# A change to a kernel

A Trainium2 kernel in Tile. Each change is traced through the code before it is run; then its result is given, and at the end why.

## The inputs

From the reference program:

~~~python
D_MODEL = 1024
BATCH = 1
SEQ = 256
DEPTH = 4
GRID_W = 64
CTX_LEN = 256
N_MIXERS = 3
D_FF = 4 * D_MODEL
RMS_EPS = 1e-6
ROPE_BASE = 10000.0
Q_BLOCK = 128
FOURIER_GROUPS = 4
DIFF_HEADS = D_MODEL // 128
DIFF_HEAD_DIM = D_MODEL // (2 * DIFF_HEADS)
DIFF_V_DIM = 2 * DIFF_HEAD_DIM
MLA_HEADS = 16
MLA_NOPE_DIM = 64
MLA_ROPE_DIM = 32
MLA_V_DIM = 64
MLA_Q_RANK = 256
MLA_KV_RANK = 128
MLA_DOWN = MLA_Q_RANK + MLA_KV_RANK + MLA_ROPE_DIM
N_FOURIER = (DEPTH + 2) // 3
N_DIFF = (DEPTH + 1) // 3
N_MLA = DEPTH // 3
DEPTH_2 = 1
N_META = 16
MIX_WIDTH = D_MODEL
POOL_WIDTH = MIX_WIDTH // 2
POOL_WINDOWS = (2, 4, 8, 16)
N_POOL_GROUPS = 4
POOL_GROUP = POOL_WIDTH // N_POOL_GROUPS
GLA_HEADS = 4
GLA_VDIM = MIX_WIDTH - POOL_WIDTH
GLA_HEAD_V = GLA_VDIM // GLA_HEADS
GLA_KDIM = GLA_VDIM // 2
GLA_HEAD_K = GLA_KDIM // GLA_HEADS
GATE_RANK = 16
GATE_NORMALIZER = 16.0
CHUNK = 64
N_GROUPS = 4
EXPERTS_PER_GROUP = 4
N_EXPERTS = N_GROUPS * EXPERTS_PER_GROUP
EPS = 1e-6
def setup_inputs(seed=0):
    out = dict(first_inputs(seed))
    for name, value in second_inputs(seed + 1).items():
        if name != "x":
            out[name + "_2"] = value
    return out
def setup_inputs(seed=0):
    import zlib
    import numpy as np
    out = dict(_drawn_inputs(seed))
    spreads = {}
    factors = {'diff_lambda_q1': 7.6,
     'diff_subln_g': 3.131,
     'mla_q_norm_g': 8.0,
     'mla_kv_norm_g': 8.0,
     'b_router_group_2': 21.829,
     'b_router_expert_2': 4.819}
    for name, (base, spread) in spreads.items():
        noise = np.random.default_rng([zlib.crc32(name.encode()), seed]).standard_normal(out[name].shape)
        drawn = base * np.exp(spread * noise) if base else spread * noise
        out[name] = __import__('jax').numpy.asarray(drawn.astype(out[name].dtype))
    for name, factor in factors.items():
        out[name] = (out[name] * factor).astype(out[name].dtype)
    return out
~~~

## The kernel

This version passes the check below. Parts that the changes do not touch are left out, as marked.

~~~python
import math
from collections import deque
from contextlib import ExitStack
from itertools import chain
import numpy as np
import concourse.bass as bass
import concourse.tile as tile
from concourse import mybir
from concourse.masks import make_identity
F32 = mybir.dt.float32
F32R = mybir.dt.float32r
I32 = mybir.dt.int32
# ... lines 13 to 16 left out
P = 128
D = 1024
NT = D // P
LAT = 256
TOK = 512
FF = 4096
EPS = 1e-6
UC = 1024
BANKS = {"a": 3, "b": 2, "w": 3}
# ... lines 26 to 32 stand in the diff
LAM_INIT = 0.8 - 0.6 * math.exp(-0.3 * 1)
CHUNK_ENDS = (15, 79, 143, 207, 271)
ALL = (0, 1, 2, 3, 4)
def _rows(w, kt):
    n = w.shape[1]
    return w.reshape(kt, P, n).transpose(1, 0, 2).reshape(P, kt * n)
def _cols(v):
    v = v.reshape(v.shape[:-1] + (v.shape[-1] // P, P))
# ... lines 41 to 47 left out
def _weight_units(stages):
    u = []
    def mt(name, layer, m, n=P, kt=8, c0=None):
        c0 = m * P if c0 is None else c0
        u.append((kt * n, lambda i: _rows(i[name][layer][:, c0:c0 + n], kt)))
    def mlp(l):
# ... lines 54 to 56 left out
        def b(c):
            for q in range(4):
                u.append((UC, lambda i, q=q: _rows(
# ... lines 60 to 65 left out
    for l in stages:
# ... lines 67 to 70 left out
        if KINDS[l] == "fourier":
            idx = _fourier_rows()
            for m in range(8):
                u.append((UC, lambda i, m=m, j=j: _rows(i["fourier_w"][j][idx, m * P:(m + 1) * P], 8)))
        elif KINDS[l] == "diff":
            for h in range(8):
                for s in range(2):
                    mt("diff_w_qkv", j, s * 8 + h)
                if h % 2:
                    for z in range(2):
                        u.append((UC, lambda i, j=j, c0=(15 + h) * P, z=z: _rows(
                            i["diff_w_qkv"][j][z * 512:(z + 1) * 512, c0:c0 + 256], 4)))
            for m in range(8):
                mt("diff_w_o", j, m)
        else:
            for m in range(3):
                mt("mla_w_down", j, m)
            u.append((512, lambda i: _rows(_rope_pair(i["mla_w_down"][0][:, 384:416])[:, np.arange(64) ^ 32], 8)))
            for q in range(4):
                u.append((UC, lambda i, q=q: _rows(_mla_q(i["mla_w_uq"][0], q), 2)))
                u.append((512, lambda i, q=q: _mla_kv(i["mla_w_ukv"][0], q)))
# ... lines 92 to 107 left out
def second_units(u, mt):
    mt("w_in_2", 0, None, 16, c0=2048)
    for m in (8, 9, 10, 11, 0, 1, 6, 7, 4, 5, 2, 3):
        mt("w_in_2", 0, m)
    u.append((512, lambda i: i["pool_w_2"][0].transpose(1, 0, 2).reshape(P, 512)))
    for m in (12, 13, 14, 15):
        mt("w_in_2", 0, m)
    for c in (0, 512):
        for q in range(4):
            u.append((UC, lambda i, c=c, q=q: _rows(i["w_out_2"][0][q * 256:(q + 1) * 256, c:c + 512], 2)))
    for e in range(16):
        for q in range(4):
            u.append((UC, lambda i, e=e, q=q: _rows(np.concatenate(
                [i[n][0, e][q * 256:(q + 1) * 256] for n in ("w_expert_gate_2", "w_expert_up_2")], axis=1), 2)))
        for q in range(2):
            u.append((UC, lambda i, e=e, q=q: i["w_expert_down_2"][0, e][q * P:(q + 1) * P]))
# ... lines 124 to 134 left out
def _tables():
# ... lines 136 to 140 left out
    s0 = sin[:, :P].copy()
# ... lines 142 to 158 left out
    causal = (i[:, None] <= i[None, :]) & (i[:, None] // 64 == i[None, :] // 64)
    t["iota"] = np.tile(np.arange(1, P + 1, dtype=np.float32)[None], (P, 1))
    t["upto"] = (i[:, None] <= i[None, :]).astype(np.float32)
    t["causal"] = causal.astype(np.int32)
    return t
def prepare(i, stages=ALL):
    a = dict(_tables())
# ... lines 166 to 172 stand in the diff
    a["g_last"] = _cols(np.stack([i["final_g"], i["norm_mix_w_2"][0]]))
    a["four_b"] = _cols(i["fourier_b"])
    lam = np.stack([i["diff_lambda_q1"][0], i["diff_lambda_q2"][0],
                    i["diff_lambda_k1"][0], i["diff_lambda_k2"][0]])
    a["lam"] = np.broadcast_to(lam[None], (P, 4, 64))
    a["subln"] = i["diff_subln_g"][0][:, None]
    a["g_q"] = _cols(i["mla_q_norm_g"][0])
# ... lines 180 to 186 left out
    a["g_ffn"] = np.broadcast_to(i["norm_ffn_w_2"][0][None], (P, D))
    a["g_ffnT"] = _cols(i["norm_ffn_w_2"][0])
    a["router"] = _rows(np.concatenate([i["w_router_group_2"][0], i["w_router_expert_2"][0]], axis=1), 8)
    a["g_out"] = np.broadcast_to(i["final_norm_w_2"][None], (P, D))
    a["route_b"] = np.broadcast_to(rb[None], (P, 20))
    units = _weight_units(stages)
    ws = np.zeros((len(units), P, UC), np.float32)
    for n, (c, make) in enumerate(units):
        ws[n, :, :c] = make(i)
    a["ws"] = ws.reshape(-1, UC)
# ... lines 197 to 199 left out
class Weights:
# ... lines 201 to 209 left out
    def load(s):
        while s.loaded < len(s.widths) and s.loaded < s.done + RAW_BUFS + len(s.more):
            u = s.loaded
            k = (u - s.start) % (RAW_BUFS + len(s.more)) - RAW_BUFS
            if k < 0:
                s.raw[u] = s.b.fix.tile([P, UC], F32, name=f"raw{u}", tag="raw", bufs=RAW_BUFS)
            else:
                s.raw[u] = s.more[k]
            w = s.widths[u]
            step = 512 if s.more and u == s.start else w
            for c in range(0, w, step):
                s.b.nc.sync.dma_start(s.raw[u][:, c:c + step], s.b.a["ws"][bass.ds(s.rows[u], P), c:c + step])
            s.loaded += 1
    def piece(s):
# ... lines 224 to 226 left out
        if s.part == 0:
            s.hl[u] = tuple(s.b.fix.tile([P, UC], F32R, name=f"{n}{u}", tag=n, bufs=HL_BUFS)
# ... lines 229 to 235 left out
        if s.part * step >= w:
# ... lines 237 to 239 left out
            s.load()
        return True
    def tick(s, n=3):
        for _ in range(n):
# ... lines 244 to 252 left out
        for _ in range(n):
            del s.hl[s.freed]
            s.freed += 1
class Builder:
    def __init__(s, ctx, tc, a, out, stages, dump):
        s.ctx, s.tc, s.nc, s.a, s.out, s.dump = ctx, tc, tc.nc, a, out, dump
        nc = s.nc
        s.fix = ctx.enter_context(tc.tile_pool(name="fix", bufs=1))
        s.ps = ctx.enter_context(tc.tile_pool(name="ps", bufs=1, space=PSUM))
        s.stages = stages
        s.cond = s.const("cond", [P, 8, 2])
        widths = [c for c, _ in _weight_units(stages)]
        s.w = Weights(s, widths[:len(widths) - EXPERT_UNITS] if 4 in stages else widths)
        s.x = s.fix.tile([P, NT, TOK], F32, name="x")
        if stages[0] > 0:
            for ct in range(NT):
                nc.sync.dma_start(s.x[:, ct, :], a["x0"][:, ct * TOK:(ct + 1) * TOK])
        if stages[0] > 0:
            for n, shape in (("mod_b", [P, 4, 48]), ("g_mix", [P, 4, NT]), ("g_mlp", [P, 4, NT]), ("g_last", [P, 2, NT])):
                setattr(s, n, s.const(n, shape))
        s.ident = s.fix.tile([P, P], F32, name="ident")
        make_identity(nc, s.ident)
        s.ones = s.fix.tile([P, 32], F32, name="ones")
        nc.vector.memset(s.ones, 1.0)
        t = s.fix.tile([P, TOK], F32, name="thirty", tag="tmp", bufs=4)
        nc.vector.memset(t, 1.0 / 32)
        s.thirty_r = s.fix.tile([P, P], F32R, name="thirty_r")
        nc.vector.tensor_copy(s.thirty_r, t[:, :P])
        s.eps = s.fix.tile([P, 1], F32, name="eps")
        nc.vector.memset(s.eps, EPS)
# ... lines 283 to 295 stand in the diff
        v = t
        if len(shape) == 3:
            v = t.rearrange("p a b -> p (a b)")
        src = s.a[name]
        if len(src.shape) == 3:
            src = src.rearrange("p a b -> p (a b)")
        s.nc.sync.dma_start(v, src)
        return t
    def bank(s, name, tag):
        return s.ps.tile([P, TOK], F32, name=name, tag=tag, bufs=BANKS[tag])
    def split(s, src, hi, lo):
        s.nc.scalar.copy(hi, src)
# ... lines 308 to 316 left out
    def streams(s, n):
        return [(r, slice(r * LAT, (r + 1) * LAT)) for r in range(n // LAT)]
    def sq_acc(s, src, q=0):
        n = src.shape[-1]
        k, acc, last = s.acc.get(q, (0, None, None))
        tag, bufs = ("acc", 2) if k == 0 else ("sq", 3)
        new = s.fix.tile([P, SEQ2], F32, name="sq", tag=tag, bufs=bufs)[:, :n]
        s.nc.scalar.activation(new, src, AF.Square)
        if k == 0:
            acc = new
        elif k < NT - 1:
            s.added = s.nc.vector.tensor_add(acc, acc, new).ins
        else:
            last = new
        s.acc[q] = (k + 1, acc, last)
        if s.scale is not None:
            hi, lo, a = s.hhi[:, k, LAT:TOK], s.hlo[:, k, LAT:TOK], s.scale[:, k, 0:1]
            s.nc.scalar.activation(hi, src, AF.Copy, scale=a)
            s.behind.append((lo, src, a, hi.bitcast(F32)))
            if k < 5 or k > 5:
                with ExitStack() as ctx:
                    if k > 5:
                        ctx.enter_context(s.tc.issue_after(s.added))
# ... lines 340 to 342 left out
    def col_rsqrt(s, accs, n, ch, name, tag="b"):
# ... lines 344 to 346 left out
        for t, k in toks:
            for i, acc in enumerate(accs):
                nc.tensor.matmul(st[:k, 2 * t:2 * t + 2], acc[:, t * P:t * P + k], s.ones[:, 0:2],
# ... lines 350 to 356 left out
    def row_rsqrt(s, accs, n, ch, name, tag="b"):
        rs = s.col_rsqrt(accs, n, ch, name, tag)
        r = s.bank(f"r_{name}", tag)
        for t in range((n + P - 1) // P):
            k = min(P, n - t * P)
            s.nc.tensor.matmul(r[:, t * P:t * P + k], rs[:k, t:t + 1].to_broadcast([k, P]), s.ident[:k, :k],
                               start=True, stop=True)
        return r
    def rsqrt(s, out, src, scale, eps=None):
# ... lines 366 to 368 left out
        if eps is None:
            root = nc.scalar.activation(q, src, AF.Sqrt, bias=s.eps[:p], scale=scale)
            nc.vector.tensor_scalar(v, src, scale, EPS, op0=ALU.mult, op1=ALU.add)
        else:
            nc.vector.scalar_tensor_tensor(v, src, scale, eps, op0=ALU.mult, op1=ALU.add)
# ... lines 374 to 377 left out
        return root.ins, nc.vector.scalar_tensor_tensor(out, v, 1.5, q, op0=ALU.add, op1=ALU.mult).ins
    def rstd(s, n, name, q=0):
        _, acc, last = s.acc.pop(q)
        return s.row_rsqrt([acc, last], n, D, name)
    def norm_h(s, q, a, b, name):
# ... lines 383 to 385 left out
        for ct in range(NT):
# ... lines 387 to 390 left out
            nc.vector.scalar_tensor_tensor(lo, u, b[:, ct, q:q + 1], hi.bitcast(F32), op0=ALU.add, op1=ALU.subtract)
    def norm_mix(s, l):
        return lambda q: s.norm_h(q, s.amod[l][:, 0], s.modt[l][:, 0:8], f"mix{l}")
    def norm_mlp(s, l):
        return lambda q: s.norm_h(q, s.amod[l][:, 1], s.modt[l][:, 24:32], f"mlp{l}")
    def late_mix(s, l):
        b = s.fix.tile([P, NT, 2], F32, name="fb32", tag="fb32")
        s.fb = tuple(s.fix.tile([P, NT, 2], F32R, name=f"fb{q}", tag=f"fb{q}") for q in range(2))
        s.nc.vector.memset(b, 0.0)
        s.nc.vector.tensor_scalar(b[:, :, 0], s.modt[l][:, 0:8, 0], 16.0, None, op0=ALU.mult)
        s.split(b, *s.fb)
        s.scale = s.amod[l][:, 0]
        def after(q):
            _, acc, last = s.acc.pop(q)
            s.scale, s.late = None, s.col_rsqrt([acc, last], LAT, D, f"mix{l}{q}")
        return after
    def late_norm(s, l):
        b = s.modt[l][:, 24:32, 0:1].to_broadcast([P, NT, 2])
        s.split(b, s.hhi[:, :, TOK:], s.hlo[:, :, TOK:])
        s.scale = s.amod[l][:, 1]
        def after(q):
            s.scale, s.late = None, s.rstd(LAT, f"mlp{l}{q}", q)
        return after
    def mod_steps(s, l, pool, parts=((0, 1), (2, 3), (4, 5)), bufs=4):
        nc = s.nc
        raws, order = deque(), deque((c, kt) for part in parts for kt in range(NT) for c in part)
        def load():
# ... lines 418 to 424 stand in the diff
        for part in parts:
            m = len(part)
            n = m * LAT
            ps = s.bank(f"mod{l}_{part[0]}", "a")
            for kt in range(NT):
                ws = [raws.popleft() for _ in part]
                for j in range(4):
                    nc.tensor.matmul(ps[32 * j:32 * j + 32, :n], s.csilu[:, 2 * kt:2 * kt + 32], ws[j * m // 4][:, j * n % UC:j * n % UC + n],
                                     start=kt == 0, stop=kt == NT - 1, skip_group_check=True)
                for _ in part:
                    load()
                yield
            sb = s.fix.tile([P, TOK], F32, name=f"modsb{l}_{part[0]}", tag="tmp", bufs=4)
            nc.scalar.copy(sb[:, :n], ps[:, :n])
            yield
            s.mod_rows(l, part[0], m, sb)
            yield
    def mod_tiles(s, l):
        if l not in s.modt:
            s.modt[l] = s.fix.tile([P, 48, 2], F32, name=f"modt{l}", tag="modt", bufs=3)
            s.amod[l] = s.fix.tile([P, 2, NT, 2], F32, name=f"amod{l}", tag="amod", bufs=3)
    def mod_rows(s, l, c, m, sb):
        nc = s.nc
        tp = s.bank(f"modtp{l}_{c}", "b")
        for q in range(2 * m):
            nc.tensor.transpose(tp[:, q * P:(q + 1) * P], sb[:, q * P:(q + 1) * P], s.ident)
        v = tp[:, :m * LAT].rearrange("p (q j x) -> p j q x", q=2 * m, j=4)
        ct = slice(8 * c, 8 * c + 8 * m)
        nc.vector.tensor_add(s.modt[l][:, ct].rearrange("p (j q) x -> p j q x", j=4), v[:, :, :, 0:2],
                             s.mod_b[:, l, ct].rearrange("p (j q) -> p j q", j=4).unsqueeze(3).to_broadcast([P, 4, 2 * m, 2]))
        for k, g in ((1, s.g_mix), (4, s.g_mlp)):
# ... lines 456 to 500 stand in the diff
            s.nc.vector.scalar_tensor_tensor(s.x[:, ct, c], ps[:, c], gates[:, ct, q:q + 1], s.x[:, ct, c],
                                             op0=ALU.mult, op1=ALU.add)
            if stats:
                s.sq_acc(s.x[:, ct, c], q)
                if stats == "last":
                    s.gain_last(ct)
    def gain_last(s, ct):
        v, hi, lo = s.x[:, ct, LAT:], s.hhi[:, ct, META:SEQ2], s.hlo[:, ct, META:SEQ2]
        s.nc.scalar.activation(v, s.x[:, ct, :LAT], AF.Copy, scale=s.g_last[:, 0, ct:ct + 1])
        s.sq_acc(v, 1)
        g = s.g_last[:, 1, ct:ct + 1]
        s.nc.scalar.activation(hi, v, AF.Copy, scale=g)
        s.nc.vector.scalar_tensor_tensor(lo, v, g, hi.bitcast(F32), op0=ALU.mult, op1=ALU.subtract)
    def gemm_k8(s, n, evac, mts=8, head=3, tail=0, src=None, after=None, late=False, together=False, w=None):
        hi, lo = src or (s.hhi, s.hlo)
        streams, w = s.streams(n), w or n
# ... lines 517 to 519 left out
        if head:
            us = [s.w.take() for _ in range(head)]
            pss = [s.bank(f"gk{m}", "wwwaa"[m]) for m in range(head)]
            cols = [slice(0, w)] if late or together or n == LAT else [c for _, c in streams]
            for c in cols:
                for k in range(NT):
                    for m in range(head):
                        part(pss[m], us[m], c, [k])
                        if c is cols[-1] and k == NT - 1:
                            s.w.free()
                            evac(m, pss[m], streams)
# ... lines 531 to 533 left out
        for m in range(head, mts - tail):
# ... lines 535 to 537 left out
            evac(m, ps, streams)
            s.w.tick()
        if tail:
            us = [s.w.take() for _ in range(tail)]
            for q, c in streams:
                for z, u in enumerate(us):
# ... lines 544 to 546 left out
                    if q == len(streams) - 1:
                        s.w.free()
                    evac(m, ps, [(q, c)])
                    if q == len(streams) - 1:
# ... lines 551 to 555 left out
    def mlp(s, l, n, filler, after):
        nc = s.nc
        gates = s.modt[l][:, 40:48]
        streams = s.streams(n)
        with s.tc.tile_pool(name=f"mlp{l}", bufs=1) as ph:
            fill = filler(ph)
# ... lines 562 to 568 left out
            def up(c):
                hid[c] = tuple(ph.tile([P, 4, n], F32R, name=f"hid{q}_{c}", tag=f"hid{q}", bufs=2)
                               for q in range(2))
                def evac(m, ps, _):
                    r = s.fix.tile([P, TOK], F32, name="relu", tag="tmp", bufs=4)
                    if n == LAT:
                        add = ph.tile([P, 1], F32, name="add", tag="add", bufs=2)
                        nc.vector.tensor_copy(add, ps[:, n:n + 1])
                        nc.vector.tensor_mul(r[:, :n], ps[:, :n], rms)
                        nc.scalar.activation(r[:, :n], r[:, :n], AF.Relu, bias=add)
                    else:
                        nc.scalar.activation(r[:, :n], ps[:, :n], AF.Relu)
                    q = s.fix.tile([P, TOK], F32, name="relu2", tag="tmp", bufs=4)
                    nc.scalar.activation(q[:, :n], r[:, :n], AF.Square)
                    s.anchors = nc.scalar.copy(hid[c][0][:, m], q[:, :n]).ins, nc.vector.tensor_sub(
# ... lines 584 to 590 left out
            def down(c):
                hl = hid.pop(c)
                for z in range(4):
                    u = s.w.take()
                    for m in range(2):
# ... lines 596 to 599 left out
                        s.residual(2 * z + m, ps, gates, streams, stats=c == 7 and ("last" if l == 3 else True))
# ... lines 601 to 603 left out
            def last_down(c):
                hl = hid.pop(c)
                us = [s.w.take() for _ in range(4)]
                for q, cols in streams:
# ... lines 608 to 628 left out
            else:
                if l == 3:
                    s.meta_tokens()
                elif l + 1 in s.stages:
# ... lines 633 to 638 left out
    def biased(s, gb, gates):
        def evac(ct, ps, streams):
            for q, c in streams:
                t = s.fix.tile([P, LAT], F32, name="y", tag="u", bufs=3)
                s.nc.scalar.activation(t, ps[:, c], AF.Identity, bias=gb[:, ct, q:q + 1], scale=gates[:, ct, q:q + 1])
# ... lines 644 to 646 left out
    def fourier_tables(s, ph):
        m1 = s.const("m1", [P, 3], ph)
        fb = s.const("four_b", [P, 2, NT], ph)
        tabs = []
        for name, w, u in (("dft_ch", 384, 258), ("dft_seq", 512, 512)):
            raw = ph.tile([P, 1024], F32, name=f"raw_{name}", tag="rawtab", bufs=1)
            s.nc.sync.dma_start(raw[:, :2 * w], s.a[name])
            tabs.append([ph.tile([P, 2, u], F32R, name=f"{name}{q}") for q in range(2)])
            s.split(raw[:, :2 * w].rearrange("p (k c) -> p k c", k=2)[:, :, :u], *tabs[-1])
        s.tables = m1, fb, *tabs
    def fourier(s, l, n, fill):
        nc, j = s.nc, l // 3
        modt = s.modt[l]
        with s.tc.tile_pool(name=f"four{l}", bufs=1) as ph:
            m1, fb, (chh, chl), (sqh, sql) = s.tables
            gb = ph.tile([P, NT, 2], F32, name="gb")
# ... lines 663 to 666 left out
            def stage1(g):
# ... lines 668 to 670 left out
                for t in range(nt):
# ... lines 672 to 675 left out
                    s.anchors = nc.scalar.activation(hi[:, t], ps[:, :258], AF.Copy, scale=r).ins, \
# ... lines 677 to 679 left out
            def stage2(g):
                hi, lo = ab.pop(g)
                pp, pq = s.bank(f"p{g}", "w"), s.bank(f"q{g}", "w")
                def shift(ps, f):
                    s.mm(ps, [(chh[:, k, f], chl[:, k, f], s.fb[0][:, 2 * g + k], s.fb[1][:, 2 * g + k])
# ... lines 685 to 697 left out
                nc.scalar.copy(sp, pp[:, :n])
                nc.scalar.copy(sq, pq[:, :n])
                for k, (src, sc, other) in enumerate(((sq, 1, pp), (sp, 0, pq))):
                    f = s.fix.tile([P, TOK], F32, name="f", tag="tmp", bufs=4)
                    nc.vector.scalar_tensor_tensor(f[:, :n], src, m1[:, sc:sc + 1], other[:, :n],
                                                   op0=ALU.mult, op1=ALU.add)
                    s.split(f[:, :n], fhi[:, 2 * g + k], flo[:, 2 * g + k])
            stage1(0)
            for g in range(4):
                if g + 1 < 4:
                    stage1(g + 1)
                stage2(g)
                with s.tc.issue_after(s.anchors[0]), s.tc.issue_after(s.anchors[1]):
# ... lines 711 to 717 stand in the diff
        H = P + 1
        with s.tc.tile_pool(name="first", bufs=1) as ph:
            xt = ph.tile([P, 4, D], F32, name="xt", tag="big")
            for q in range(4):
                nc.sync.dma_start(xt[:, q], s.a["x0"][:, q * D:(q + 1) * D])
            tabs = {}
            for name, w in (("dft_half", 516), ("dft_ch", 768)):
                raw = ph.tile([P, 768], F32, name=f"raw_{name}", tag="rawtab")[:, :w]
# ... lines 726 to 730 left out
            fb = s.const("four_b", [P, 2, NT], ph)
            s.mod_b = s.const("mod_b", [P, 4, 48])
            s.g_mix = s.const("g_mix", [P, 4, NT])
            s.g_mlp = s.const("g_mlp", [P, 4, NT])
            s.g_last = s.const("g_last", [P, 2, NT])
            fill = s.mod_steps(0, ph, ((0, 1), (2,), (3, 4)))
# ... lines 737 to 739 left out
            for t in range(4):
                for z in range(2):
                    q = s.fix.tile([P, TOK], F32, name="sq", tag="tmp", bufs=4)
                    nc.scalar.activation(q, xt[:, t, z * TOK:(z + 1) * TOK], AF.Square,
                                         accum_out=(ss if z == 0 else rs)[:, t:t + 1])
# ... lines 745 to 748 left out
                s.rsqrt(rs[:, c], ss[:, c], 1.0 / D)
                for u in (t - 1, t):
                    for z in range(2):
                        c = slice(z * TOK, (z + 1) * TOK)
                        q = s.fix.tile([P, TOK], F32, name="xn", tag="tmp", bufs=4)
                        nc.vector.tensor_scalar(q, xt[:, u, c], rs[:, u:u + 1], None, op0=ALU.mult)
                        s.split(q, s.hhi[:, 2 * u + z, :TOK], s.hlo[:, 2 * u + z, :TOK])
            for ct in range(NT):
                tp = s.bank(f"xT{ct}", "b")
                for t in range(4):
                    nc.tensor.transpose(tp[:, t * P:(t + 1) * P], xt[:, t, ct * P:(ct + 1) * P], s.ident)
# ... lines 760 to 762 left out
            for ct in range(NT):
                z, c = ct // 4, slice(ct % 4 * P, (ct % 4 + 1) * P)
                for r in range(2):
# ... lines 766 to 768 left out
                    nc.scalar.copy(F[:, ct, r], ps[:, :W])
                next(fill)
            next(fill)
            with s.tc.issue_after(s.mod_dma.ins):
                s.w.load()
            modt = s.modt[0]
            Fm = [ph.tile([P, NT, 2, W], F32R, name=f"Fm{z}") for z in range(2)]
            b16 = ph.tile([P, NT, 2], F32, name="b16")
            nc.vector.tensor_scalar(b16, modt[:, 0:8], 16.0, None, op0=ALU.mult)
            c0 = ph.tile([P, NT, 2], F32, name="c0")
            nc.vector.tensor_mul(c0, F[:, :, :, 0], s.amod[0][:, 0])
            nc.vector.tensor_add(c0, c0, b16)
            s.split(c0, Fm[0][:, :, :, 0], Fm[1][:, :, :, 0])
            for ct in range(NT):
                for r in range(2):
                    hi, lo, v = (t[:, ct, r, 1:] for t in (*Fm, F))
                    a = s.amod[0][:, 0, ct, r:r + 1]
                    nc.scalar.activation(hi, v, AF.Copy, scale=a)
# ... lines 787 to 789 left out
            for g in range(4):
# ... lines 791 to 803 left out
                nc.scalar.activation(sp, vp, AF.Copy, scale=m1[:, 0:1])
                nc.scalar.copy(sq, vq)
                nc.scalar.copy(rp[:, :, 0:P - 1], vp[:, :, P - 1:0:-1])
                nc.scalar.activation(rsp[:, :, 0:P - 1], vp[:, :, P - 1:0:-1], AF.Copy, scale=m1[:, 0:1])
                on_act = nc.scalar.copy(rq[:, :, 0:P - 1], vq[:, :, P - 1:0:-1]).ins
                fa, fb_ = (s.fix.tile([P, 2, LAT], F32, name=n, tag="tmp", bufs=4) for n in ("fa", "fb"))
                stt = nc.vector.scalar_tensor_tensor
                m = slice(0, P - 1)
                stt(fa[:, :, 0:H], sq, m1[:, 1:2], vp, op0=ALU.mult, op1=ALU.add)
                nc.vector.tensor_add(fb_[:, :, 0:H], sp, vq)
                stt(fa[:, :, H:], rq[:, :, m], m1[:, 0:1], rp[:, :, m], op0=ALU.mult, op1=ALU.add)
                on_dve = stt(fb_[:, :, H:], rq[:, :, m], m1[:, 2:3], rsp[:, :, m], op0=ALU.mult, op1=ALU.add).ins
                for k, v in enumerate((fa, fb_)):
                    s.split(v.rearrange("p r k -> p (r k)"), s.hhi[:, 2 * g + k, :TOK], s.hlo[:, 2 * g + k, :TOK])
                with s.tc.issue_after(on_act), s.tc.issue_after(on_dve):
                    s.w.tick([1, 2, 2, 2][g])
                with s.tc.issue_after(last.ins):
                    for _ in range([1, 1, 2, 2][g]):
                        next(fill)
            gb = ph.tile([P, NT, 2], F32, name="gb")
            nc.vector.tensor_mul(gb, modt[:, 16:24, :], fb[:, 0, :].unsqueeze(2).to_broadcast([P, NT, 2]))
            biased = s.biased(gb, modt[:, 16:24])
# ... lines 826 to 831 left out
    def diff(s, l, n, fill):
        nc = s.nc
        for _ in fill:
            pass
        modt = s.modt[l]
        with s.tc.tile_pool(name="diff", bufs=1) as ph:
# ... lines 838 to 845 left out
            nc.vector.tensor_scalar(lam[:, 2:3], lam[:, 2:3], -LAM_INIT, None, op0=ALU.add)
# ... lines 847 to 852 left out
            scale = 64 ** -0.5
# ... lines 854 to 859 left out
            def project_first():
                us = [s.w.take() for _ in range(2)]
                pss = [s.bank(f"pj0{q}", "w") for q in range(2)]
                for q, c in s.streams(TOK):
# ... lines 864 to 869 left out
            def project(h, which, ps=None):
# ... lines 871 to 876 left out
                r = s.fix.tile([P, TOK], F32, name="pr", tag="tmp", bufs=4)
                if which == 0:
                    nc.scalar.activation(r, ps, AF.Copy, scale=scale)
                else:
                    nc.scalar.copy(r, ps)
# ... lines 882 to 892 left out
                for m, (a, b) in enumerate((halves, halves[::-1])):
                    nc.scalar.copy(hi[a, m], r[a])
                    nc.vector.tensor_sub(lo[a, m] if which else hi[b, m], r[a], hi[a, m].bitcast(F32))
                    if which:
                        nc.scalar.copy(hi[b, m], r[a])
# ... lines 898 to 914 left out
            def softmax(h, qt):
# ... lines 916 to 921 left out
                for m in range(2):
# ... lines 923 to 929 left out
                    e.append(ph.tile([P, nq, nk], F32, name=f"e{m}", tag=f"e{m}", bufs=2 - m))
                    for z in range(nq):
                        nc.scalar.activation(e[m][:, z], v[:, z], AF.Exp, bias=st[:, 0, m, z:z + 1],
                                             accum_out=st[:, 1, m, z:z + 1])
# ... lines 934 to 1047 left out
    def mla(s, l, n, fill):
        nc = s.nc
        for _ in fill:
            pass
        modt = s.modt[l]
        with s.tc.tile_pool(name="mla", bufs=1) as ph:
# ... lines 1054 to 1056 left out
            scale = 96 ** -0.5
# ... lines 1058 to 1222 left out
    def meta_tokens(s):
# ... lines 1224 to 1226 left out
        acc = meta[:, 3 * P:3 * P + META]
# ... lines 1228 to 1236 left out
    def mix_second(s, ph, h, g, r_ffn):
# ... lines 1238 to 1253 left out
        root, _ = s.rsqrt(rs[:, 2:4], v[:, 0:2], 1.0 / D)
        s.anchors = root, nc.vector.tensor_mul(rs[:, 2:4], rs[:, 2:4], rs[:, 0:2]).ins
# ... lines 1256 to 1269 left out
        with s.tc.tile_pool(name="mixers", bufs=1) as mx:
            s.mixers(mx, turned)
        return s.out_second(h, g, r_ffn)
    def out_second(s, h, g, rs):
# ... lines 1274 to 1277 left out
        def finish(t, z, ps):
# ... lines 1279 to 1285 left out
            acc = ss[:, 2 * z + t:2 * z + t + 1]
# ... lines 1287 to 1332 left out
    def ffn_second(s, mo, h, rs, lg, n, later):
# ... lines 1334 to 1339 left out
        for z, t, v in halves:
            j = s.fix.tile([P, TOK], F32, name="sqr", tag="tmp", bufs=4)
            acc = ss[:, 2 * z + t:2 * z + t + 1]
# ... lines 1343 to 1353 left out
    def mixers(s, mx, turned):
# ... lines 1355 to 1357 left out
        gb = s.const("gate_b", [P, 2], mx)
# ... lines 1359 to 1367 left out
        ps = s.bank("glr", "w")
# ... lines 1369 to 1378 left out
        def gates():
# ... lines 1380 to 1396 left out
            for i in range(2):
                c0 = 0
                for c, c1 in enumerate(CHUNK_ENDS[:4]):
                    nc.scalar.activation(ke[:, i, c0:c1 + 1], b[:, i, c0:c1 + 1], AF.Exp, scale=-1.0 / 16,
                                         bias=bl[:, i, c:c + 1])
                    c0 = c1 + 1
# ... lines 1403 to 1452 left out
        kt = new([P, 2, LAT], "kt")
# ... lines 1454 to 1514 left out
        for h in range(4):
            q = s.fix.tile([P, TOK], F32, name="osq", tag="tmp", bufs=4)
            nc.scalar.activation(q[:, :LAT], o[:, h], AF.Square)
            nc.tensor.matmul(ss[32 * h:32 * h + 32, :LAT], s.ones, q[:, :LAT], start=True, stop=True,
                             skip_group_check=True)
# ... lines 1520 to 1529 left out
            t = s.fix.tile([P, TOK], F32, name="py", tag="tmp", bufs=4)
# ... lines 1531 to 1551 left out
        nc.vector.tensor_tensor(sel, val, mx.unsqueeze(2).to_broadcast([P, n, 4]), op=ALU.is_equal)
# ... lines 1553 to 1555 left out
        nc.vector.tensor_tensor(sel, sel, top.unsqueeze(2).to_broadcast([P, n, 4]), op=ALU.is_equal)
    def route(s, mo, lg_ps, rs, later):
# ... lines 1558 to 1579 left out
        ps = s.bank("rank", "b")
# ... lines 1581 to 1586 left out
        nc.vector.scalar_tensor_tensor(t4[0:1, 0], size[0:1], most[0:1], group_row, op0=ALU.is_equal, op1=ALU.mult,
                                       accum_out=t4[0:1, 1, 0:1])
# ... lines 1589 to 1591 left out
        def add(e, lo, hi):
            for q in range(lo, hi):
                s.w.rows.append(regs[e // 4] + (base + P * (e % 4 * 6 + q)))
                s.w.widths.append(UC)
        def register(p):
            regs.append(nc.values_load(at[0:1, p:p + 1], engines=[mybir.EngineType.SP], min_val=0, max_val=top))
        register(0)
        add(0, 0, 4)
        for e in range(4):
            if e < 3:
                add(e + 1, 0, 4)
                add(e, 4, 6)
        s.w.load()
        with s.tc.issue_after(found):
# ... lines 1606 to 1612 left out
            nc.vector.tensor_scalar(flat[:, 5:16:5], first[:, 1:4], -1.0, 1.0, op0=ALU.mult, op1=ALU.add)
# ... lines 1614 to 1616 left out
        with s.tc.issue_after(end):
# ... lines 1618 to 1621 left out
        for e in range(3, 16):
            if e + 1 < 16:
                add(e + 1, 0, 4)
            add(e, 4, 6)
        s.w.load()
        return r
    def slots(s, mo, gs, gl, el, mx, place, ps, upto, ones, iota, rs):
# ... lines 1629 to 1634 left out
        ex, pg, pick = new([2, 4], "ex"), new([2], "pg"), new([2, 4, 4], "pick")
        nc.vector.tensor_sub(ex, gl, mx.unsqueeze(2).to_broadcast([P, 2, 4]))
        nc.scalar.activation(ex, ex, AF.Exp)
        sel, t4 = new([2, 4], "sel"), new([2, 4], "t4")
        nc.vector.tensor_mul(pick, el, gs.unsqueeze(3).to_broadcast([P, 2, 4, 4]))
        nc.vector.reduce_sum(sel, pick.rearrange("p t g e -> p t e g"), axis=AX.X)
# ... lines 1641 to 1643 left out
        nc.vector.scalar_tensor_tensor(t4, o1, -1e30, sel, op0=ALU.mult, op1=ALU.add)
# ... lines 1645 to 1652 left out
        nc.vector.tensor_scalar(w1, w2, 1.0, None, op0=ALU.add)
# ... lines 1654 to 1656 left out
        nc.vector.tensor_mul(o1, o1, w1.unsqueeze(2).to_broadcast([P, 2, 4]))
        nc.vector.tensor_mul(o2, o2, w2.unsqueeze(2).to_broadcast([P, 2, 4]))
        comb = new([2, 5], "comb")
        nc.vector.tensor_add(comb[:, :, 0:4], o1, o2)
        nc.vector.tensor_copy(comb[:, :, 4:5], rs.unsqueeze(2))
        tmp, slot, in0, big = new([2, 4], "rtmp"), new([2, 3], "slot"), new([2, 4], "in0"), new([2, 1], "big")
        perm = [mo.tile([P, 3, P], F32R, name=f"perm{t}") for t in range(2)]
        nc.vector.tensor_mul(tmp, gs, ps[:, 0:8].rearrange("p (t g) -> p t g", t=2))
        nc.vector.tensor_mul(pick[:, :, 0:3], place[:, 1:4].unsqueeze(1).to_broadcast([P, 2, 3, 4]),
                             tmp.unsqueeze(2).to_broadcast([P, 2, 3, 4]))
        nc.vector.reduce_sum(slot, pick[:, :, 0:3], axis=AX.X)
        for t in range(2):
            nc.vector.tensor_tensor(perm[t], iota.unsqueeze(1).to_broadcast([P, 3, P]),
                                    slot[:, t].unsqueeze(2).to_broadcast([P, 3, P]), op=ALU.is_equal)
        nc.vector.tensor_mul(in0, gs, place[:, 0:1].to_broadcast([P, 2, 4]))
        nc.vector.reduce_sum(big[:, :, 0], in0, axis=AX.X)
        end = nc.vector.tensor_mul(o1, comb[:, :, 0:4], big.to_broadcast([P, 2, 4])).ins
        return (perm, comb, o1), end
    def experts(s, mo, perm, comb, large, rs, n, h):
# ... lines 1676 to 1690 left out
        def slots():
# ... lines 1692 to 1697 left out
            for z in range(2):
                tp = s.bank(f"back{z}", "b")
                m = 2 - z
                for q in range(2 * m):
                    nc.tensor.transpose(tp[:, q * P:(q + 1) * P], perm[q % 2][:, 2 * z + q // 2].bitcast(F32), s.ident)
                nc.scalar.copy(back[:, 2 * z:2 * z + m], tp[:, :m * LAT].rearrange("p (g t) -> p g t", t=LAT))
        def up(e):
# ... lines 1705 to 1713 left out
            for b, ps in zip(blocks(e), pss):
                a = s.fix.tile([P, LAT], F32, name="sg", tag="u", bufs=3)
                last = nc.scalar.activation(a, ps[:, :LAT], AF.Silu, scale=rs[:, b:b + 1] if e < 4 else cw[:, b - 2, 4:5])
                if e == 15:
                    with s.tc.issue_after(last.ins):
# ... lines 1719 to 1722 left out
                for k in range(2):
                    nc.tensor.transpose(tp[:, k * P:(k + 1) * P], a[:, k * P:(k + 1) * P], s.ident)
# ... lines 1725 to 1774 left out
    def run(s):
        nc, st = s.nc, s.stages
        none = lambda ph: iter(())
        if st[0] > 0:
            s.w.load()
            if st[0] < 4:
                with s.tc.tile_pool(name="start", bufs=1) as pool:
                    for _ in s.mod_steps(st[0], pool):
                        pass
            after = s.late_mix(3) if st[0] == 3 else s.norm_mix(st[0])
            for q, c in s.streams(TOK if st[0] < 3 else LAT):
# ... lines 1786 to 1794 left out
        for k, l in enumerate(st):
# ... lines 1796 to 1802 left out
            else:
                getattr(s, KINDS[l])(l, TOK if l < 3 else LAT, iter(()))
            if l == 3:
                tables.close()
            if l == 2 and 3 in st:
                s.fourier_tables(tables.enter_context(s.tc.tile_pool(name="tables", bufs=1)))
            nxt = st[k + 1] if k + 1 < len(st) else 4
            filler, after = none, lambda q: None
# ... lines 1811 to 1821 stand in the diff
                nc.sync.dma_start(s.out[:, ct * TOK:(ct + 1) * TOK], s.x[:, ct, :])
def build(tc, a, out, stages=ALL, dump=False):
    with ExitStack() as ctx:
        Builder(ctx, tc, a, out, stages, dump).run()
def kernel(**inputs):
    import concourse.bacc as bacc
    from concourse.bass_utils import run_bass_kernel_spmd
# ... lines 1829 to 1831 left out
    out = nc.dram_tensor("out", (LAT, D), F32, kind="ExternalOutput").ap()
# ... lines 1833 to 1835 left out
    return np.asarray(r.results[0]["out"]).reshape(1, LAT, D)
~~~

## The check

Each version is built for the chip and then run in the instruction-level simulator with its race detector on. The run must end, and the outputs must be finite and agree with the reference within bounds. A version can fail by a data race, a semaphore race, a deadlock, NaN or inf, wrong values, a read of memory that it has not written, or a refusal by the build. The simulator fills memory that was never written with NaN and refuses most reads of bytes that still belong to an earlier tile. Tile gives a tile its slot at its first write; tiles of one tag take their slots in the order in which the code first writes them, while other ready work may be reordered; a deadlock over slots is found when the kernel is built.

## Change 1, to the kernel above

~~~diff
--- before.py
+++ after.py
@@ -26,7 +26,6 @@
 HL_BUFS = 5
 RAW_BUFS = 4
 META = 16
-MOD_STEP = 1024
 MORE = 3
 SEQ2 = META + LAT
 KINDS = ("fourier", "diff", "mla", "fourier")
@@ -166,7 +165,8 @@
     x = np.concatenate([i["x"][0], i["ctx"][0]], axis=0)
     a["x0"] = _rows(x if stages[0] == 0 else x.T, x.shape[0] // P if stages[0] == 0 else NT)
     a["cond"] = _cols(np.stack([i["c"][0], i["c_ctx"]])).transpose(0, 2, 1)
-    a["mod_w"] = i["mod_w"]
+    a["mod_w"] = i["mod_w"][stages[0] % 4]
+    a["mod_wT"] = i["mod_w"].transpose(0, 2, 1)
     a["mod_b"] = _cols(i["mod_b"])
     a["g_mix"] = _cols(i["norm_mix_g"])
     a["g_mlp"] = _cols(i["norm_mlp_g"])
@@ -283,13 +283,12 @@
         s.hhi = s.fix.tile([P, NT, TOK + 2], F32R, name="hhi")
         s.hlo = s.fix.tile([P, NT, TOK + 2], F32R, name="hlo")
         s.scale, s.behind = None, []
+        s.modt, s.amod = {}, {}
         s.csilu = s.fix.tile([P, 2 * NT + 30], F32, name="csilu")
         nc.vector.memset(s.csilu, 0.0)
         nc.scalar.activation(s.csilu[:, :2 * NT].rearrange("p (k r) -> p k r", r=2), s.cond, AF.Silu)
-        s.pick = s.fix.tile([P, 33], F32, name="pick")
-        nc.vector.memset(s.pick, 0.0)
-        nc.vector.memset(s.pick[:, 1:2], 1.0)
-        s.modt, s.amod = {}, {}
+        if stages[0] < 4:
+            s.cond_rows()
         s.acc = {}
     def const(s, name, shape, pool=None, dt=F32):
         t = (pool or s.fix).tile(shape, dt, name=f"c_{name}")
@@ -418,7 +417,7 @@
             if order:
                 c, kt = order.popleft()
                 raws.append(pool.tile([P, UC], F32, name=f"mw{l}_{c}{kt}", tag="mraw", bufs=bufs))
-                s.mod_dma = nc.sync.dma_start(raws[-1], s.a["mod_w"][l, kt * P:(kt + 1) * P, c * UC:(c + 1) * UC])
+                s.mod_dma = nc.sync.dma_start(raws[-1], s.a["mod_w"][kt * P:(kt + 1) * P, c * UC:(c + 1) * UC])
         s.mod_tiles(l)
         for _ in range(bufs):
             load()
@@ -456,45 +455,48 @@
             if c <= k < c + m:
                 nc.vector.scalar_tensor_tensor(s.amod[l][:, k // 4], s.modt[l][:, 8 * k:8 * k + 8], 1.0,
                                                g[:, l, :].unsqueeze(2).to_broadcast([P, NT, 2]), op0=ALU.add, op1=ALU.mult)
-    def mod_sums(s, l, pool, cs=(0, 1, 2), bufs=4):
+    def cond_rows(s):
         nc = s.nc
-        raws, order = deque(), deque((c, kt, z) for c in cs for kt in range(NT) for z in range(2))
+        s.crow = s.fix.tile([P, 2, D], F32, name="crow")
+        for q in range(4):
+            ps = s.bank(f"crow{q}", "a")
+            for k in range(4):
+                c = 2 * (q % 2 * 4 + k) + q // 2
+                nc.tensor.matmul(ps[:, k * P:(k + 1) * P], s.csilu[:, c:c + 1].to_broadcast([P, P]), s.ident,
+                                 start=True, stop=True)
+            nc.scalar.copy(s.crow[:, q // 2, q % 2 * TOK:(q % 2 + 1) * TOK], ps)
+    def mod_sums(s, l, pool, vectors=range(6), bufs=4):
+        nc = s.nc
+        raws, order = deque(), deque((c, j) for c in vectors for j in range(NT))
         def load():
             if order:
-                c, kt, z = order.popleft()
-                raws.append(pool.tile([P, UC], F32, name=f"mw{l}_{c}{kt}{z}", tag="mraw", bufs=bufs))
-                c0 = c * 2048 + z * UC
-                nc.sync.dma_start(raws[-1], s.a["mod_w"][l, kt * P:(kt + 1) * P, c0:c0 + UC])
+                c, j = order.popleft()
+                raws.append(pool.tile([P, D], F32, name=f"mw{l}_{c}{j}", tag="mraw", bufs=bufs))
+                r0 = c * D + j * P
+                nc.sync.dma_start(raws[-1], s.a["mod_wT"][l, r0:r0 + P])
         s.mod_tiles(l)
         for _ in range(bufs):
             load()
-        for c in cs:
-            streams = range(2 if l == 1 or (l == 2 and c == 0) else 1)
-            acc = [pool.tile([P, 2048], F32, name=f"macc{l}_{c}{r}", tag=f"macc{r}", bufs=1) for r in streams]
-            for kt in range(NT):
-                for z in range(2):
-                    w = raws.popleft()
-                    for r in streams:
-                        a, k = acc[r][:, z * UC:(z + 1) * UC], s.csilu[:, 2 * kt + r:2 * kt + r + 1]
-                        if kt == 0:
-                            with s.tc.issue_after(s.anchors[0]):
-                                nc.scalar.activation(a, w, AF.Copy, scale=k)
-                        else:
-                            for h in range(0, UC, MOD_STEP):
-                                v = slice(h, h + MOD_STEP)
-                                with s.tc.issue_after(s.anchors[1]):
-                                    nc.vector.scalar_tensor_tensor(a[:, v], w[:, v], k, a[:, v], op0=ALU.mult, op1=ALU.add)
-                    load()
+        for c in vectors:
+            streams = range(2 if l < 2 or (l == 2 and c < 2) else 1)
+            n = len(streams)
+            for j in range(NT):
+                w = raws.popleft()
+                for r in streams:
+                    t = pool.tile([P, D], F32, name="msum", tag="msum", bufs=1)
+                    with s.tc.issue_after(s.anchors[1]):
+                        nc.vector.scalar_tensor_tensor(t, w, 1.0, s.crow[:, r], op0=ALU.mult, op1=ALU.mult,
+                                                       accum_out=s.modt[l][:, 8 * c + j, r:r + 1])
+                load()
+                if j < NT - 1:
                     yield
-            ps = s.bank(f"mod{l}_{c}", "a")
-            for r in streams:
-                for j in range(4):
-                    nc.tensor.matmul(ps[32 * j:32 * j + 32, :], s.pick[:, 1 - r:33 - r], acc[r][:, j * TOK:(j + 1) * TOK],
-                                     start=r == 0, stop=r == len(streams) - 1, skip_group_check=True)
-            sb = s.fix.tile([P, TOK], F32, name=f"modsb{l}_{c}", tag="tmp", bufs=4)
-            nc.scalar.copy(sb, ps)
-            yield
-            s.mod_rows(l, 2 * c, 2, sb)
+            m = s.modt[l][:, 8 * c:8 * c + 8, 0:n]
+            with s.tc.issue_after(s.anchors[1]):
+                nc.vector.tensor_add(m, m, s.mod_b[:, l, 8 * c:8 * c + 8].unsqueeze(2).to_broadcast([P, NT, n]))
+                if c in (1, 4):
+                    g = (s.g_mix, s.g_mlp)[c // 4]
+                    nc.vector.scalar_tensor_tensor(s.amod[l][:, c // 4, :, 0:n], m, 1.0, g[:, l, :].unsqueeze(2).to_broadcast(
+                        [P, NT, n]), op0=ALU.add, op1=ALU.mult)
             yield
     def residual(s, ct, ps, gates, streams, stats=True):
         for q, c in streams:
@@ -711,7 +713,7 @@
                     s.w.tick()
             for _ in fill:
                 pass
-            nc.vector.tensor_mul(gb, modt[:, 16:24, :], fb[:, j, :].unsqueeze(2).to_broadcast([P, NT, 2]))
+            nc.vector.tensor_mul(gb[:, :, 0:1], modt[:, 16:24, 0:1], fb[:, j, :].unsqueeze(2))
             s.gemm_k8(n, s.biased(gb, modt[:, 16:24]), src=(fhi, flo), after=s.late_norm(l))
     def fourier_first(s):
         nc = s.nc
@@ -1811,11 +1813,11 @@
             if nxt < 4:
                 filler, after = (lambda ph, nxt=nxt: s.mod_sums(nxt, ph)), s.norm_mix(nxt)
                 if l == 0:
-                    filler = lambda ph, f=filler: chain(s.mod_steps(0, ph, ((5,),)), f(ph))
+                    filler = lambda ph, f=filler: chain(s.mod_sums(0, ph, (5,)), f(ph))
                 if l == 1 and 3 in st:
-                    filler = lambda ph: chain(s.mod_sums(2, ph), s.mod_sums(3, ph, (0, 1)))
+                    filler = lambda ph: chain(s.mod_sums(2, ph), s.mod_sums(3, ph, range(4)))
                 if l == 2 and 1 in st:
-                    filler = lambda ph: s.mod_sums(3, ph, (2,))
+                    filler = lambda ph: s.mod_sums(3, ph, (4, 5))
             s.mlp(l, TOK if l < 2 else LAT, filler, after)
         if s.dump:
             for ct in range(NT):
~~~

### Trace

1. The hunks, in order.
- `MOD_STEP` is removed.
- `a["mod_w"]` becomes one layer, `stages[0] % 4`; `a["mod_wT"]` is new, shape [4, 6144, 1024].
- `s.pick` is removed; `s.cond_rows()` is called after the Silu that writes `csilu`.
- The `mod_steps` load drops the index `l`.
- `cond_rows` is new: `crow` [P, 2, 1024] in `fix`, four PSUM tiles of tag "a". `mod_sums` is rewritten: tags "mraw" and "msum", `accum_out` into `modt`; tags "macc0/1" and the `mod_rows` call go.
- `gb` in `fourier` is written in column 0 only.
- The fillers in `run` take new arguments; vector 5 of layer 0 moves from `mod_steps` to `mod_sums`.

2. Does `mod_steps` still load the right layer? Its printed callers are `s.mod_steps(0, ph, ((0, 1), (2,), (3, 4)))` and `s.mod_steps(st[0], pool)` under `st[0] > 0`. With `ALL`, only the first runs, and `stages[0] % 4` is 0. The layer matches. The only printed uses of `MOD_STEP` and `s.pick` lie in the removed lines; the `pick` in `slots` is a local.

3. Are the `cond_rows` indices right? Column 2·kt + r of `csilu` holds silu of channel kt·128 + p of stream r. With `c = 2 * (q % 2 * 4 + k) + q // 2`:
- q=0: c = 0, 2, 4, 6, so kt 0..3, r=0, into `crow[:, 0, 0:512]`.
- q=1: c = 8..14, kt 4..7, r=0, into `crow[:, 0, 512:1024]`.
- q=2: c = 1..7, kt 0..3, r=1, into `crow[:, 1, 0:512]`.
- q=3: c = 9..15, kt 4..7, r=1, into `crow[:, 1, 512:1024]`.

The matmul gives out[m, n] = Σ_p csilu[p, c]·ident[p, n] = csilu[n, c], the same row on every partition. So `crow[p, r, kt*128+n]` is silu(cond_r) at channel kt·128+n, as needed.

4. PSUM use there. Each matmul has `start=True, stop=True` on its own 128 columns. The Trainium skill, "PSUM — Partial Sum Buffer", states that the first-matmul flag clears written-bits and leaves data; nothing accumulates here, so the four blocks survive. All 512 columns are written before `nc.scalar.copy`. Tag "a" has 3 slots: q=3 needs the slot of q=0, freed by that copy, which depends only on four matmuls, and these on `csilu` and `ident`, both written earlier in `__init__`. No cycle forms. The stationary operand is fp32 in SBUF, 128 partitions in dim 0 with a later step of 0, so every element stays within its own partition's row. The output is fp32 PSUM, read by ScalarE, which may read it.

5. Is the new sum the same product? For (c, j), `r0 = c * D + j * P`: (0,0) gives rows 0..127, (2,3) rows 2432..2559, (5,7) rows 6016..6143 of 6144. Partition p holds the 1024 input weights of output r0+p, a contiguous row. `(w * 1.0) * crow[:, r]` summed along the free axis gives modulation output c·1024 + j·128 + p, placed at `modt[l][:, 8c+j, r]`. `mod_b` uses `_cols`, index 8c+j for the same element, and `tensor_add` adds it after all eight j. The form with `accum_out` and `op1=ALU.mult` is a VectorE instruction with both SBUF inputs starting at partition 0, output and accumulator fp32 in SBUF. How the builder picks the accumulate operation is left out; `route` uses `op1=ALU.mult` with `accum_out` too, which fits but does not prove a sum. `amod[:, c // 4]` gives index 0 for c=1 with `g_mix` and index 1 for c=4 with `g_mlp`, the pairing of `mod_rows`.

6. Which columns are written, and who reads column 1? The old `mod_rows` wrote both columns always; now only `0:n`.
- l=0, c=5: n=2; `mlp(0, TOK)` reads `modt[0][:, 40:48]` for q=0,1. Written.
- l=1: n=2 for all six vectors.
- l=2: n=2 for c=0,1, serving `norm_mix(2)` on both streams (`modt[:, 0:8]`, `amod[:, 0]`). c=2..5 have column 0 only. `late_norm` reads `24:32, 0:1`, `sq_acc` reads `s.scale[:, k, 0:1]`, `mlp(2, LAT)` has the one stream q=0.
- l=3: column 0 only. `late_mix` reads `0:8, 0`; `fourier` now reads `16:24, 0:1`; `biased` reads `gb[:, ct, q:q + 1]` with n=LAT, so q=0.

The open question is the gate `modt[2][:, 16:24]` in `mla`, called with n=TOK, and whether layer 2 ends in `late_norm` or in `norm_mlp` for q=1. Those lines are left out. The printed facts: the old code held zeros plus bias there, since `streams` was 1 for old c=1,2, so no result that matters used column 1; `mlp(2)` runs at LAT. A read of it would now meet unwritten bytes, but no printed line makes one.

7. Slots of "modt" and "amod", `bufs=3`. Layer 3 takes the "modt" slot of layer 0 at its first `accum_out`, in the filler of `mlp(1)`, after `mod_sums(2)`. All readers of `modt[0]` are in layer 0. Layer 3's column 1 keeps layer 0's bytes, unread by step 6. The slot is free when asked for.

8. Tags "mraw" and "msum". In `mlp(0)` the chain runs `mod_sums(0, (5,))`: four loads, then one per j until eight are made; `load()` follows the readers of the popped tile, so load 5 waits on trip j=0 only. `mod_sums(1)` starts once that generator ends, with all eight tiles consumed. "msum" has one slot; each tile has a single VectorE write and no reader, so the next write on the same engine waits on the one before. `issue_after(s.anchors[1])` points at a VectorE instruction traced earlier, set in `evac`. The edges run forward only.

9. Yield counts, since `mlp` drives the filler in left-out lines. New: 7 + 1 = 8 per vector. Old: 16 + 2 = 18 per pair. Totals old to new: layer 0, 10 + 54 = 64 to 8 + 48 = 56; layer 1, 54 + 36 = 90 to 48 + 32 = 80; layer 2, 18 to 16. Fewer steps finish sooner, so vector 5 of layer 0 is traced after 8 steps, against 10 before, ahead of its first read in `residual`. A bare `next(fill)` could run past the end; the driving lines are left out.

10. Space. `fix` grows by 2·1024·4 = 8192 bytes a partition, less 160 for `pick` (132, padded to a multiple of 32), for the whole kernel. The MLP pools lose up to 16384 ("macc") and gain 4096 ("msum"): net −4096 for layers 0 and 1, and about 8192 − 8192 + 4096 = +4096 for layer 2, whose "hid" tiles are half as wide. The phases `first`, `diff`, `mla`, `mixers` and the experts carry the full 8192 more. Their tile lists are left out, so the total cannot be formed.

11. Weighing. No printed line leads to a failure. The possible faults, by order met: a space refusal at build from the 8 KiB `crow`; then a left-out read of column 1 of `modt[2]` in `mla`. The riskiest new access is column 1 of `modt[3]`, left unwritten; `gb[:, :, 0:1]` with `modt[:, 16:24, 0:1]` closes it. The version is expected to pass.

Verdict before the run: it passes the check (chance of passing: 62 in 100).

### Result

The version passed the check. It also gave the right result on a Trainium2 chip.

## Why change 1 passed

A near version read memory that it had not written, or went out of bounds:

~~~text
RuntimeError: Attempt to read data for sbuf tensor modt3_8814 (id: 1302) accessed memory that's potentially conflicting with
  - modt0_139 (line 443, 
~~~

From that version to this one:

~~~diff
--- before.py
+++ after.py
@@ -714,5 +714,5 @@
             for _ in fill:
                 pass
-            nc.vector.tensor_mul(gb, modt[:, 16:24, :], fb[:, j, :].unsqueeze(2).to_broadcast([P, NT, 2]))
+            nc.vector.tensor_mul(gb[:, :, 0:1], modt[:, 16:24, 0:1], fb[:, j, :].unsqueeze(2))
             s.gemm_k8(n, s.biased(gb, modt[:, 16:24]), src=(fhi, flo), after=s.late_norm(l))
     def fourier_first(s):
~~~

`mod_sums` now writes only the needed streams. For l=3, `range(2 if l < 2 or (l == 2 and c < 2) else 1)` gives n=1, so `accum_out` and `tensor_add` touch column 0 of `modt[3]` only. Tag "modt" has `bufs=3`, so the fourth tile reuses the slot of `modt0`, and column 1 keeps layer 0's bytes.

The near version kept `tensor_mul(gb, modt[:, 16:24, :], ...)`, which reads both columns. Its message names that pair: a read of `modt3_8814` conflicting with `modt0_139`. The part printed names no instruction, but only this line differs. The deciding rule comes from the message and the simulator's check, not from a skill page: most reads of bytes that still belong to an earlier tile are refused, this one among them. The same line passed before the change because `mod_rows` filled both columns from `v[:, :, :, 0:2]`.

This version reads `modt[:, 16:24, 0:1]` into `gb[:, :, 0:1]`. Layer 3 runs at LAT, so `biased` takes q=0 only and leaves column 1 of `gb` unread. On a chip the near version's stale product would likely have gone unused for the same reason (not run).

The trace in hindsight. The forecast was right. Steps 6 and 7 decided it: column 1 of `modt[3]` is unwritten, the slot was layer 0's, and the narrowed `gb` line avoids it, as step 11 named.

Steps 5, 6, 9 and 10 rested partly on left-out lines or builder behaviour. The pass and the chip result settle them: the accumulator output sums, `mla` makes no failing read of column 1 of `modt[2]`, the shorter fillers (56, 80 and 16 steps) are driven safely, and the 8192 bytes of `crow` fit. Neither possible fault of step 11 is present in this version.

To carry over. When a change narrows which columns of a pooled tile get written, list every later read of that tile and check its slice, including whole-width reads whose extra result is discarded. In a reused slot the unwritten columns still belong to the earlier tile, and the simulator refuses most reads of them.
